# A change to a kernel

A Trainium2 kernel in raw Bass. Each change is traced through the code before it is run; then its result is given, and at the end why.

## The inputs

From the reference program:

~~~python
D_MODEL = 1024
BATCH = 1
SEQ = 512
DEPTH = 2
MIX_WIDTH = D_MODEL
MLA_HEADS = 8
MLA_NOPE_DIM = 64
MLA_ROPE_DIM = 32
MLA_V_DIM = 64
MLA_Q_LORA = 384
MLA_KV_LORA = 256
MLA_WIDTH = MLA_HEADS * MLA_V_DIM
ROPE_THETA = 10000.0
Q_BLOCK = 128
CONV_CH = MIX_WIDTH - MLA_WIDTH
CONV_GROUPS = 8
CONV_K = 31
IN_COLS = MLA_Q_LORA + MLA_KV_LORA + MLA_ROPE_DIM + 2 * CONV_CH
D_FF = 2816
FFN_CONV_K = 3
EPS = 1e-6
DEPTH_2 = 1
HEAD_DIM = 64
N_HEADS = D_MODEL // HEAD_DIM
NSA_HEADS = N_HEADS // 2
SWA_HEADS = N_HEADS - NSA_HEADS
NSA_KV = 2
NSA_GROUP = NSA_HEADS // NSA_KV
SWA_KV = 2
SWA_GROUP = SWA_HEADS // SWA_KV
MIX_WIDTH_2 = (NSA_HEADS + SWA_HEADS) * HEAD_DIM
SWA_WINDOW = 128
NSA_WINDOW = 512
CMP_LEN = 32
CMP_STRIDE = 16
CMP_HIDDEN = 256
SLC_BLOCK = 64
SLC_TOPK = 16
NSA_BRANCHES = 3
BAND_QBLOCK = 128
SLC_QCHUNK = 64
CONV_WIDTH = 3
RMS_EPS = 1e-6
NEG = -1e30
BIG = 1e9
IN_WIDTH = int(sum(IN_SIZES))
IN_SPLITS = [int(v) for v in np.cumsum(IN_SIZES)[:-1]]
def setup_inputs(seed=0):
    out = dict(first_inputs(seed))
    for name, value in second_inputs(seed + 1).items():
        if name != "x":
            out[name + "_2"] = value
    return out
def setup_inputs(seed=0):
    import zlib
    import numpy as np
    out = dict(_drawn_inputs(seed))
    spreads = {}
    factors = {'g_mix': 5.745,
     'g_q': 8.0,
     'g_kv': 8.0,
     'g_conv_ln': 4.236,
     'b_conv_ln': 3.011,
     'g_ffn': 3.615,
     'b_dw_ffn': 2.997,
     'swa_sinks_2': 5.153,
     'conv_b_2': 3.495,
     'b_dw_conv': 3.233}
    for name, (base, spread) in spreads.items():
        noise = np.random.default_rng([zlib.crc32(name.encode()), seed]).standard_normal(out[name].shape)
        drawn = base * np.exp(spread * noise) if base else spread * noise
        out[name] = __import__('jax').numpy.asarray(drawn.astype(out[name].dtype))
    for name, factor in factors.items():
        out[name] = (out[name] * factor).astype(out[name].dtype)
    return out
~~~

## The kernel

This version passes the check below. Parts that the changes do not touch are left out, as marked.

~~~python
import concourse.bass as bass
from concourse import mybir
from contextlib import ExitStack, contextmanager
import numpy as np
P = 128
D, SEQ, DEPTH = 1024, 512, 2
KD = D // P
NT = SEQ // P
EPS = 1e-6
H, NOPE, ROPE, VD = 8, 64, 32, 64
HQ = NOPE + ROPE
QL, KVL = 384, 256
KQ, KKV = QL // P, KVL // P
# ... lines 14 to 18 left out
FF = 2816
KF = FF // P
RAW = 4
SPL = 2
# ... lines 23 to 30 left out
SLABS = S_DN + 4 * KD
GROUPS = SLABS // RAW
# ... lines 33 to 36 left out
Q_O = Q_VAR + KD + 1
Q_DN = Q_O + KD + 1
# ... lines 39 to 56 left out
LCOLS = 384
# ... lines 58 to 61 left out
C2_APRE, C2_APOST, C2_NSA, C2_SWA, C2_FPRE, C2_FPOST, C2_FIN, C2_BFFN = (
# ... lines 63 to 75 left out
S2_DN = S2_UP + 2 * KF
G2 = DEPTH * GROUPS
SC_CMP, SC_SLC, SC_WIN, SC_SWA = range(4)
PAIRS = H2 // 2
UNITS = [(b, c, t) for c in range(PAIRS) for t in range(NT) for b in (SC_SLC, SC_WIN)] + \
    [(SC_SWA, c, t) for c in range(PAIRS) for t in range(NT)]
U_NSA = 2 * PAIRS * NT
# ... lines 83 to 87 left out
K_EYE, K_SWAP, K_DIAG, K_PREV, K_CMP, K_ROWV, K_INVF, K_TURN, K_SIGN, K_COS, K_SIN = (
    0, 128, 256, 384, 512, 512 + NT * NC, 637, 638, 639, 640, 1152)
KCOLS = 1664
class Tally:
    def __init__(self, sem, before, per):
        self.sem, self.before, self.per = sem, before, per
    def at(self, layer, n):
        return layer * self.per + (n + self.before)
class Link:
    def __init__(self, eng, sem):
        self.eng, self.sem, self.base, self.n, self.total = eng, sem, 0, 0, 0
# ... lines 99 to 104 left out
    def loop(self, trips, per):
        outer, before = self.base + self.n, self.total
# ... lines 107 to 111 left out
def build(nc, A, out):
# ... lines 113 to 115 left out
    with ctx:
# ... lines 117 to 121 left out
        H_HI = -(-nc.sbuf_base // 32) * 32
# ... lines 123 to 128 left out
        cols = sb("cols", [P, C2 + LCOLS])
        lc = sb("lc", [P, LCOLS])
        ones = sb("ones", [P, P])
        epsc = sb("epsc", [P, 1])
        r_in = sb("r_in", [P, NT])
        trig = sb("trig", [P, SEQ])
        tz = sb("tz", [P, 4, SEQ])
        ssq = sb("ssq", [P, SEQ])
        sq = sb("sq", [P, SEQ])
        rstd = sb("rstd", [P, 2, SEQ])
        zr = sb("zr", [P, 2, SEQ])
# ... lines 140 to 150 left out
        eye = const[:, K_EYE:K_EYE + P]
# ... lines 152 to 154 left out
        def at(name, shape, off, dt=f32):
            n = int(np.prod(shape[1:])) * 4
            assert off + n <= ARENA, (name, off + n)
            return nc.alloc_sbuf_tensor_at(name, shape, dt, offset=A0 + off)
        KB = 1024
        x_in = at("x_in", [P, NT, D], 0)
        rows = at("rows", [P, 9, P], 16 * KB)
        pos_i = at("pos_i", [P, SEQ], 24 * KB, i32)
        ang = at("ang", [P, SEQ], 26 * KB)
        turns = at("turns", [P, SEQ], 28 * KB)
# ... lines 165 to 171 stand in the diff
        c_lo = at("c_lo", [P, KQ + KKV, SEQ], 20 * KB, f32r)
        pr = at("pr", [P, 3, SEQ], 10 * KB)
        pt = at("pt", [P, 2, SEQ], 20 * KB)
        qT = at("qT", [P, H, SEQ], 30 * KB)
        kT = at("kT", [P, H, SEQ], 46 * KB)
# ... lines 177 to 181 left out
        a_hi = at("a_hi", [P, KF, SEQ], 0, f32r)
        a_lo = at("a_lo", [P, KF, SEQ], 44 * KB, f32r)
# ... lines 184 to 189 left out
        ct_all = at("ct_all", [P, PAIRS, NT, 2, P], 38 * KB)
        yw = at("yw", [P, PAIRS, SEQ], 38 * KB)
        yn = at("yn", [P, PAIRS, SEQ], 74 * KB)
# ... lines 193 to 197 left out
        pt2 = at("pt2", [P, 2, 2 * NT, P], 66 * KB)
        cs = at("cs", [P, 2, H2 * NC], 28 * KB)
        mix = at("mix", [P, KD, SEQ], 68 * KB)
        hid = at("hid", [P, 4, 2 * NC], 84 * KB)
        kcT = at("kcT", [P, 2 * NC], 85 * KB)
# ... lines 203 to 214 stand in the diff
            return Tally(sem(name), before, per)
        hi_ready = tally("hi_ready", 0, SLABS)
        lo_ready = tally("lo_ready", RAW, SLABS)
        slab_used = tally("slab_used", 0, SLABS)
        loaded = [sem(f"loaded{i}") for i in range(3)]
        rows_ready = [sem(f"rows_ready{i}") for i in range(DEPTH + 1)]
# ... lines 221 to 228 left out
        x_done = tally("x_done", KD, 2 * KD)
        ssq_done = tally("ssq_done", 0, Q_DN)
        stat_done = tally("stat_done", 0, 6)
        rstd_done = tally("rstd_done", 0, 5)
# ... lines 233 to 265 left out
        u_lo = tally("u_lo", 0, KC)
        z1_done = tally("z1_done", 0, 2 * KF)
        zr_done = tally("zr_done", 0, 2 * KF)
        z_done = tally("z_done", 4, 2 * KF)
        g_done = tally("g_done", 0, KF)
# ... lines 271 to 276 stand in the diff
        rc_done = tally("rc_done")
        sw_done = tally("sw_done")
        rope_done = tally("rope_done")
        v2_done, gate_done = tally("v2_done"), tally("gate_done")
        w2_ready, sinks_ready = sem("w2_ready"), sem("sinks_ready")
        vg_ready = [sem(f"vg_ready{i}") for i in range(RAW)]
# ... lines 283 to 322 left out
        def split_aps(g, n0):
# ... lines 324 to 327 left out
            if n0 == S_UQ - 1:
                src = lambda a, b: lambda w: w[:, n0 % w.shape[1], 0:KD * P].rearrange("p (k o n) -> p k o n", k=KD, o=1)[
                    :, :, :, a:b].to_broadcast([P, KD, 2, b - a])
                dst = lambda a, b: lambda w: w[:, n0 % w.shape[1], 0:KD * P].rearrange("p (k z h n) -> p k z h n", k=KD, z=2, h=2)[
# ... lines 332 to 334 left out
            if S_UQ <= n0 < S_UKV:
                src = lambda a, b: lambda w: w[:, n0 % w.shape[1], 0:KQ * 2 * HQ].rearrange("p (k h n) -> p k h n", k=KQ, h=2)[:, :, :, a:b]
                dst = lambda o, n, a, b: lambda w: w[:, n0 % w.shape[1], 0:KQ * 2 * P].rearrange("p (k n) -> p k n", k=KQ)[
# ... lines 338 to 344 left out
        def _(sp):
            def load(g, n0, dst, src):
                if n0 not in JOINED or isinstance(g, int):
                    sp.wait_ge(lo_ready.sem, g * RAW + (n0 + (n0 + 1 in JOINED and not isinstance(g, int)) - RAW + 1 + lo_ready.before))
                sp.dma_start(dst, src).then_inc(raw_ready[n0 % RAW], 16)
# ... lines 350 to 357 left out
            sp.dma_start(pos_i[:, :], A["positions"].to_broadcast([P, SEQ])).then_inc(loaded[2], 16)
            sp.dma_start(const[:, :], A["consts"]).then_inc(loaded[0], 16)
            sp.dma_start(x_in[:, :, :], A["x"][0].rearrange("(t p) d -> p t d", p=P)).then_inc(loaded[1], 16)
            sp.wait_ge(fixed_p.sem, 1)
            for b in range(1, DEPTH + 1):
                for dst, src in ROWS[b]:
                    sp.dma_start(dst, src).then_inc(rows_ready[b], 16)
            sp.dma_start(sinks[:, :], A["swa_sinks_2"].to_broadcast([P, H2])).then_inc(sinks_ready, 16)
            with sp.Fori(0, DEPTH) as L:
# ... lines 367 to 387 left out
                with sp.Fori(0, KD // 2) as i:
                    load_down(g + i * 2, S_DN, i, d_dn, L * KF)
            for i, (_, _, c) in enumerate(T_ORDER):
                load(G2, i, slot(i, KD, P), d_in2[:, :, c:c + P])
            for i in range(KD // VG_K):
                to, of = slot(S2_V + i, VG_K, VG), d_in2[:, i * VG_K:(i + 1) * VG_K, :]
                (o0, c0, n0), *more = VG_COLS
                load(G2, S2_V + i, to[:, :, o0:o0 + n0], of[:, :, c0:c0 + n0])
                for o, c, n in more:
                    sp.dma_start(to[:, :, o:o + n], of[:, :, c:c + n]).then_inc(vg_ready[(S2_V + i) % RAW], 16)
            sp.wait_ge(x_done.sem, x_done.at(DEPTH, 0))
            for dst, t in ((w2k[:, :, 0:HD2], 0), (w2k[:, :, HD2:], 0), (w2v[:, :, :], 1)):
                sp.dma_start(dst, A["cmp_w2_2"][0, t].rearrange("(m p) n -> p m n", p=P)).then_inc(w2_ready, 16)
            for t in range(2):
                for q in range(JS // 4):
                    load(G2, S2_CMP + t * (JS // 4) + q, slot(S2_CMP + t * (JS // 4) + q, 4, CHID),
                         A["cmp_w1_2"][0, t].rearrange("(j p) n -> p j n", p=P)[:, 4 * q:4 * q + 4, :])
            for m in range(KD):
                load(G2, S2_O + m, slot(S2_O + m, KD, P), d_out2[:, :, m * P:(m + 1) * P])
            with sp.Fori(0, KF // 2) as i:
# ... lines 408 to 416 stand in the diff
            def mm3(o, w, m, start, stop):
                (wh, wl), (mh, ml) = w, m
                mm(o, wh, mh, start=start, stop=False)
                mm(o, wh, ml, start=False, stop=False)
                return mm(o, wl, mh, start=False, stop=stop)
            def slab_ready(g, n0):
                pe.wait_ge(lo_ready.sem, g * RAW + (n0 + 1 + lo_ready.before))
            def sums(L, n_ready, n_free):
                pe.wait_ge(ssq_done.sem, ssq_done.at(L, n_ready - 1))
                if n_free is not None:
                    pe.wait_ge(rstd_done.sem, rstd_done.at(L, n_free))
                mm(STAT[:, :], ones[:, :], ssq[:, :], start=True, stop=False)
                pe.wait_ge(ssq_done.sem, ssq_done.at(L, n_ready))
                mm(STAT[:, :], ones[:, :], sq[:, :], start=False, stop=True).then_inc(stat_done.sem, 1)
            def sums_ring(n_free, use):
                pe.wait_ge(rstd_done.sem, rstd_done.at(N, n_free))
# ... lines 433 to 444 left out
            for c in range(KD):
                if c >= 4:
                    pe.wait_ge(x_done.sem, c - 3)
                for t in range(NT):
                    last = nc.tensor.transpose(bank[c % 4][:, t * P:(t + 1) * P], x_in[:, t, c * P:(c + 1) * P], eye)
# ... lines 450 to 452 left out
            mm(STAT[:, :], ones[:, :], spread[:, :, :].rearrange("p t n -> p (t n)"), start=True, stop=True).then_inc(stat_done.sem, 1)
            for b in range(1, DEPTH + 1):
                turn_rows(b)
            def up_slab(g, L, i, s, s0, order, k0, between=None):
                slab_ready(g, s0 + s)
                pe.wait_ge(z_done.sem, z_done.at(L, i * 4 + (s - 3)))
                w = parts(s0 + s, KD, P)
                for n, k in enumerate(order):
                    if k0 is not None:
                        pe.wait_ge(op_lo.sem, op_lo.at(L, k0 + n + 1))
                    last = mm3(bank[s][:, :], (w[0][:, k, :], w[1][:, k, :]), (h_hi[:, k, :], h_lo[:, k, :]),
                               n == 0, n == KD - 1)
                last.then_inc(slab_used.sem, 1)
# ... lines 466 to 472 stand in the diff
                    if s % 4 == 0:
                        pe.wait_ge(x_done.sem, x_done.at(L, i * 2 + (xn + m - 1)))
                    kk = sum(DN_K[:s % 4])
                    pe.wait_ge(al_done.sem, al_done.at(L, kk + DN_K[s % 4]))
                    w = parts(s0 + s, DN_K[s % 4], P)
                    for k in range(DN_K[s % 4]):
# ... lines 479 to 484 stand in the diff
                    slab_ready(g, S_IN + i)
                    if i >= 7:
                        was, wj = IN_ORDER[i - 7]
                        if was in "ag":
                            pe.wait_ge(u_done.sem, u_done.at(L, wj + 1))
# ... lines 490 to 497 left out
                    last.then_inc(slab_used.sem, 1)
                    if i == I_CQ:
                        sums(L, Q_CQ, 1)
                    if i == I_CKV:
                        sums(L, Q_CKV, 2)
                pe.wait_ge(c_copy.sem, c_copy.at(L, KQ + KKV))
                for j in range(H // 2):
# ... lines 505 to 517 left out
                    last.then_inc(slab_used.sem, 1)
# ... lines 519 to 521 left out
                for i in range(H // 2):
# ... lines 523 to 529 left out
                    last.then_inc(kp_done.sem if i < H // 2 - 1 else slab_used.sem, 1)
# ... lines 531 to 546 left out
                for t in range(NT):
                    tok = slice(t * P, (t + 1) * P)
# ... lines 549 to 553 left out
                    last.then_inc(vp_done.sem if t < NT - 1 else slab_used.sem, 1)
# ... lines 555 to 662 left out
            for i in range(KD // VG_K):
                slab_ready(G2, S2_V + i)
                w = parts(S2_V + i, VG_K, VG)
                for t in range(NT):
                    tok = slice(t * P, (t + 1) * P)
# ... lines 668 to 764 left out
            def values2(u):
# ... lines 766 to 770 left out
                tok = slice(t * P, (t + 1) * P)
# ... lines 772 to 778 left out
                if b == SC_SWA and t == 0:
                    pe.wait_ge(y_done.sem, y_done.at(N, max(PAIRS - 1, PAIRS + c)))
# ... lines 781 to 807 left out
            for m in range(2):
                out_part(m, PAIRS, KD).then_inc(slab_used.sem, 1)
            for m in range(2, KD):
                slab_ready(G2, S2_O + m)
                pe.wait_ge(mix_done.sem, m - 1)
                out_part(m, 0, KD).then_inc(slab_used.sem, 1)
            sums(N, 2 * (PAIRS + 1) + KD + 1, 4)
            pe.wait_ge(rstd_done.sem, rstd_done.at(N, 5))
            w = [parts(S2_UP + s, KD, P) for s in range(2)]
            for s in range(2):
                slab_ready(G2, S2_UP + s)
                pe.wait_ge(z_done.sem, z_done.at(N, s - 3))
            for k in range(KD):
                pe.wait_ge(xsq_done.sem, KD + k + 1)
                last = mm(STAT[:, :], ones[:, :], xsq[:, k % 4, :], start=k == 0, stop=k == KD - 1)
                last.then_inc(xsq_used.sem if k < KD - 1 else stat_done.sem, 1)
                pe.wait_ge(op_lo.sem, op_lo.at(N, 2 * KD + k + 1))
                for s in range(2):
                    last = mm3(bank[s][:, :], (w[s][0][:, k, :], w[s][1][:, k, :]), (h_hi[:, k, :], h_lo[:, k, :]),
                               k == 0, k == KD - 1)
                    if k == KD - 1:
                        last.then_inc(slab_used.sem, 1)
            for s in range(2, 4):
# ... lines 831 to 849 stand in the diff
            link = Link(act, act_link)
            act.wait_ge(fixed_p.sem, 1)
            for dst, src in ROWS[0]:
                act.dma_start(dst, src).then_inc(rows_ready[0], 16)
            def split(L, g, n0):
                act.wait_ge(raw_ready[n0 % RAW], (g + (n0 // RAW + 1)) * 16)
                if isinstance(g, int) and g == G2 and S2_V <= n0 < S2_CMP:
                    act.wait_ge(vg_ready[n0 % RAW], 16 * (len(VG_COLS) - 1))
                if not isinstance(g, int) and S_UKV <= n0 < S_O:
                    act.wait_ge(ukv_ready[n0 - S_UKV], (L + 1) * 16)
                if n0 >= SPL:
                    act.wait_ge(slab_used.sem, g * RAW + (n0 - SPL + 1))
                for dst, src in split_aps(g, n0):
                    last = A_(dst(w_hi), src(raw), ACT.Copy)
                last.then_inc(hi_ready.sem, 1)
            def log_exp_table():
                nc.scalar.preload_act_table_set("natural_log_exp_and_others")
            def inv_root(L, n_stat, n, width, table=False):
                if table:
                    log_exp_table()
                act.wait_ge(stat_done.sem, stat_done.at(L, n_stat))
                link(A_(rstd[:, n % 2, :], STAT[:, :], ACT.Ln, bias=epsc[:, :], scale=1.0 / width))
                A_(rstd[:, n % 2, :], rstd[:, n % 2, :], ACT.Exp, scale=-0.5).then_inc(rstd_done.sem, 1)
            def op_high(L, n, dst, c):
                act.wait_ge(op_f.sem, op_f.at(L, n + 1))
                A_(dst, tz[:, c % 4, :], ACT.Copy).then_inc(op_hi.sem, 1)
            def col_rows(b, n_turn):
                act.wait_ge(setup_t.sem, n_turn)
                A_(cols[:, b * LCOLS:(b + 1) * LCOLS], bank[4 + b][:, 0:LCOLS], ACT.Copy).then_inc(cols_done.sem, 1)
# ... lines 879 to 885 left out
            for t in range(NT):
                if t >= 1:
                    act.wait_ge(in_done.sem, t)
                A_(sq_in[:, :], x_in[:, t, :], ACT.Square, accum_out=r_in[:, t:t + 1]).then_inc(in_done.sem, 1)
            act.wait_ge(in_done.sem, NT)
            link(A_(r_in[:, :], r_in[:, :], ACT.Ln, bias=epsc[:, :], scale=1.0 / D))
            A_(r_in[:, :], r_in[:, :], ACT.Exp, scale=-0.5).then_inc(in_done.sem, 1)
# ... lines 893 to 897 left out
            A_(lc[:, :], cols[:, 0:LCOLS], ACT.Copy).then_inc(lc_done.sem, 1)
            def up(g, L, i, s0, c_w1, c_b, fn):
                for j in range(2):
                    for s in (2 * j, 2 * j + 1):
                        split(L, g, s0 + s + SPL)
                        act.wait_ge(zr_done.sem, zr_done.at(L, i * 4 + (s + 1)))
# ... lines 904 to 906 left out
                        A_(tz[:, s, :], zr[:, s % 2, :], ACT.Identity, bias=c_b(ch), scale=c_w1(ch)).then_inc(z1_done.sem, 1)
                    act.wait_ge(z_done.sem, z_done.at(L, i * 4 + (2 * j + 1)))
                    A_(tz[:, 2 * j, :], tz[:, 2 * j, :], fn).then_inc(g_done.sem, 1)
                    act.wait_ge(af_done.sem, af_done.at(L, i * 2 + (j + 1)))
                    A_(a_hi[:, bass.ds(i * 2 + j, 1), :], tz[:, 2 * j + 1:2 * j + 2, :], ACT.Copy).then_inc(ah_done.sem, 1)
            with link.loop(DEPTH, 5) as L:
# ... lines 913 to 915 left out
                for i, (kind, j) in enumerate(IN_ORDER):
                    split(L, g, S_IN + i + SPL)
                    if kind in "gc":
                        act.wait_ge(slab_used.sem, g * RAW + (S_IN + i + 1))
                    if kind == "g":
# ... lines 921 to 923 left out
                        A_(tz[:, j % 2, :], bank[i % 7][:, :], ACT.Sigmoid).then_inc(sig_done.sem, 1)
                        if j == KC - 1:
                            log_exp_table()
                    if kind == "c":
                        A_(craw[:, j, :], bank[i % 7][:, :], ACT.Copy).then_inc(c_copy.sem, 1)
# ... lines 929 to 939 left out
                for j in range(H // 2):
                    split(L, g, S_UQ + j + SPL)
                    act.wait_ge(slab_used.sem, g * RAW + (S_UQ + j + 1))
# ... lines 943 to 1014 left out
                A_(lc[:, :], cols[:, bass.ds((L + 1) * LCOLS, LCOLS)], ACT.Copy).then_inc(lc_done.sem, 1)
                inv_root(L, 7, 0, D, table=True)
            N = DEPTH
            def squares_ring(nx, use, high=None):
                for c in range(KD):
                    act.wait_ge(x_done.sem, x_done.at(N, nx + c + 1))
                    if c >= 4:
                        act.wait_ge(xsq_used.sem, use * (KD - 1) + c - 3)
                    A_(xsq[:, c % 4, :], x[:, c, :], ACT.Square).then_inc(xsq_done.sem, 1)
# ... lines 1024 to 1029 left out
            def step2(n0):
                split(N, G2, n0 + SPL)
                act.wait_ge(slab_used.sem, G2 * RAW + n0 + 1)
            for i, (kind, j, _) in enumerate(T_ORDER):
# ... lines 1034 to 1036 left out
                dst = vc_raw[:, :] if kind == "vc" else tz[:, (i - 1) % 2, :]
                A_(dst, bank[i % 4][:, :], ACT.Copy, scale=HD2 ** -0.5 if kind[0] == "q" else 1.0).then_inc(rc_done.sem, 1)
                if i in (4, 5):
                    t = i - 4
                    act.wait_ge(xe_f.sem, t + 1)
                    A_(xe_hi[:, t, :, :], xe[:, t, :, :], ACT.Copy).then_inc(xe_h.sem, 1)
            for i in range(KD // VG_K):
                step2(S2_V + i)
            for t in range(NT):
                A_(v2[:, t, 0:2 * P], bank[t][:, 0:2 * P], ACT.Copy).then_inc(v2_done.sem, 1)
                A_(v2[:, t, 2 * P:3 * P], bank[t][:, 2 * P + NG:VG], ACT.Copy).then_inc(v2_done.sem, 1)
# ... lines 1048 to 1054 left out
            for t in range(2):
                act.wait_ge(hid_t.sem, t + 1)
                for m in range(2):
                    A_(hid[:, 2 * t + m, :], bank[2 + t][:, m * 64:m * 64 + 2 * NC], ACT.Copy).then_inc(hid_done.sem, 1)
            act.wait_ge(kv_mm.sem, 1)
            A_(kcT[:, :], bank[4][:, 0:2 * NC], ACT.Copy).then_inc(kv_done.sem, 1)
            act.wait_ge(kv_mm.sem, 2)
            A_(vcn[0:NC, :], bank[5][0:NC, 0:KV2 * HD2], ACT.Copy).then_inc(kv_done.sem, 1)
            for t in range(NT + 1):
                if t < NT:
                    act.wait_ge(cs_sub.sem, t + 1)
                    A_(cs[:, t % 2, :], cs[:, t % 2, :], ACT.Exp).then_inc(cs_exp.sem, 1)
                if t >= 1:
                    for e in range(2):
                        act.wait_ge(ct_mm.sem, 2 * (t - 1) + e + 1)
                        A_(ct_all[0:NC, 2 * e:2 * e + 2, t - 1, :, :],
                           CT_B[e][0:NC, :].rearrange("p (c e n) -> p c e n", c=2, e=2), ACT.Copy).then_inc(ct_done.sem, 1)
            for s in range(len(UNITS) + 2):
# ... lines 1073 to 1082 left out
                if s >= 2:
# ... lines 1084 to 1088 left out
                    for j in range(0, n, 2):
# ... lines 1090 to 1092 left out
                        A_(pt2[:, u % 2, 2 * j:2 * j + w, :], bank[4 + hv % 2][:, 0:w * P].rearrange("p (k n) -> p k n", n=P),
                           ACT.Copy).then_inc(pt_done.sem, 1)
                if s == U_NSA + 6:
                    inv_root(N, 3, 0, H2 * HD2)
                if 0 <= s - (U_NSA + 7) < PAIRS:
                    c = s - (U_NSA + 7)
                    op_high(N, KD + c, h_hi[:, c, :], c)
            inv_root(N, 4, 1, H2 * HD2)
            for c in range(PAIRS):
                op_high(N, KD + PAIRS + c, h_hi[:, PAIRS + c, :], c)
            for m in range(KD):
                step2(S2_O + m)
                A_(mix[:, m, :], bank[m % 2][:, :], ACT.Copy).then_inc(mix_done.sem, 1)
            inv_root(N, 5, 0, D)
            squares_ring(KD, 1, 2 * KD)
            inv_root(N, 6, 0, D)
            nc.scalar.preload_act_table(ACT.Gelu_apprx_tanh)
            with act.Fori(0, KF // 2) as i:
                up(i + G2, N, i, S2_UP, lambda ch: cols[:, bass.ds(ch + C2_W2, 1)],
                   lambda ch: cols[:, bass.ds(ch + C2_BFFN, 1)], ACT.Gelu_apprx_tanh)
# ... lines 1113 to 1125 stand in the diff
            link = Link(dve, dve_link)
            def col(c):
                return lc[:, c:c + 1]
            def split(g, n0):
                dve.wait_ge(hi_ready.sem, g * RAW + (n0 + 1))
                for dst, src in split_aps(g, n0):
                    last = v.tensor_tensor(dst(w_lo), src(raw), dst(w_hi).bitcast(f32), ALU.subtract)
                last.then_inc(lo_ready.sem, 1)
            def op_gen(L, n0, count, src, gcol, rn, hi, lo, before=None):
                for c in range(count + 1):
                    if c < count:
                        if before:
                            before(c)
                        if c >= 4:
                            dve.wait_ge(op_lo.sem, op_lo.at(L, n0 + c - 3))
                        v.scalar_tensor_tensor(tz[:, c % 4, :], src[:, c, :], gcol(c), rstd[:, rn(c), :],
                                               ALU.mult, ALU.mult).then_inc(op_f.sem, 1)
# ... lines 1143 to 1146 left out
            for n in range(RAW):
                v.memset(tz[:, n, :], 0.0).then_inc(lo_ready.sem, 1)
# ... lines 1149 to 1157 left out
            v.tensor_copy(eye_b[:, :], eye).then_inc(fixed.sem, 1)
# ... lines 1159 to 1173 left out
            for c in range(KD):
                dve.wait_ge(setup_t.sem, 1 + c + 1)
                v.tensor_copy(x[:, c, :], bank[c % 4][:, :]).then_inc(x_done.sem, 1)
            dve.wait_ge(in_done.sem, NT + 1)
            v.tensor_tensor(spread[:, :, :], eye.rearrange("p (o n) -> p o n", o=1).to_broadcast([P, NT, P]),
                            r_in[:, :].rearrange("p (t o) -> p t o", o=1).to_broadcast([P, NT, P]), ALU.mult).then_inc(spread_done.sem, 1)
# ... lines 1180 to 1182 left out
            v.tensor_scalar(trig[:, :], trig[:, :], const[:, K_SIGN:K_SIGN + 1], None, ALU.mult).then_inc(trig_done.sem, 1)
            dve.wait_ge(trig_done.sem, 1)
            dve.wait_ge(stat_done.sem, 1)
            v.tensor_copy(rstd[:, 0, :], STAT[:, :]).then_inc(rstd_done.sem, 1)
            def up(g, L, i, s0, shifts, tap, n_root):
                for j in range(2):
                    for s in (2 * j, 2 * j + 1):
                        dve.wait_ge(slab_used.sem, g * RAW + (s0 + s + 1))
                        if s == 0:
                            dve.wait_ge(rstd_done.sem, rstd_done.at(L, n_root))
                        v.tensor_tensor(zr[:, s % 2, :], bank[s][:, :], rstd[:, 0, :], ALU.mult).then_inc(zr_done.sem, 1)
                        split(g, s0 + s + SPL)
                        dve.wait_ge(z1_done.sem, z1_done.at(L, i * 4 + (s + 1)))
                        ch = i * 2 + (j + (s % 2) * KF)
                        for n, sh in enumerate(shifts):
                            a, b = max(0, -sh), SEQ - max(0, sh)
                            ins = v.scalar_tensor_tensor(tz[:, s, a:b], zr[:, s % 2, a + sh:b + sh], tap(n, ch), tz[:, s, a:b],
                                                         ALU.mult, ALU.add)
                            if n == 0:
                                link(ins)
# ... lines 1203 to 1206 left out
                    v.tensor_tensor(tz[:, 2 * j + 1, :], tz[:, 2 * j, :], tz[:, 2 * j + 1, :], ALU.mult).then_inc(af_done.sem, 1)
                    dve.wait_ge(ah_done.sem, ah_done.at(L, i * 2 + (j + 1)))
                    v.tensor_tensor(a_lo[:, bass.ds(i * 2 + j, 1), :], tz[:, 2 * j + 1:2 * j + 2, :],
                                    a_hi[:, bass.ds(i * 2 + j, 1), :].bitcast(f32), ALU.subtract).then_inc(al_done.sem, 1)
            def down2(g, i, splits):
                for s in range(8):
# ... lines 1213 to 1221 stand in the diff
                dve.wait_ge(rstd_done.sem, rstd_done.at(L, 1))
                v.memset(u_pad[:, :, 0:PAD], 0.0)
                v.memset(u_pad[:, :, PAD + SEQ:], 0.0)
                op_gen(L, 0, KD, x, lambda c: col(C_GMIX + c), lambda c: 0, h_hi, h_lo)
                taps = [0]
                def conv(n, upto=KC * TAPS):
                    for idx in range(taps[0], min(taps[0] + n, upto)):
# ... lines 1229 to 1231 left out
                        if k == 0:
                            dve.wait_ge(u_done.sem, u_done.at(L, c + 1))
                            ins = v.tensor_scalar(cacc[:, c, :], src, wc, col(C_BCONV + c), ALU.mult, ALU.add)
                        else:
                            dve.wait_ge(tap_done.sem, tap_done.at(L, TAP_ORDER.index((c, k - 1)) + 1))
                            ins = v.scalar_tensor_tensor(cacc[:, c, :], src, wc, cacc[:, c, :], ALU.mult, ALU.add)
                        ins.then_inc(tap_done.sem, 1)
                    taps[0] = min(taps[0] + n, max(upto, taps[0]))
                for i, (kind, j) in enumerate(IN_ORDER):
                    split(g, S_IN + i + SPL)
                    if kind == "g":
                        dve.wait_ge(sig_done.sem, sig_done.at(L, j + 1))
                        v.tensor_tensor(u_pad[:, j, PAD:PAD + SEQ], bank[(i - 1) % 7][:, :], tz[:, j % 2, :],
                                        ALU.mult).then_inc(u_done.sem, 1)
                    if kind == "r":
                        dve.wait_ge(slab_used.sem, g * RAW + (S_IN + i + 1))
# ... lines 1248 to 1250 left out
                        v.tensor_tensor(kT[64:96, 0, :], tz[0:32, 2, :], tz[0:32, 3, :], ALU.add).then_inc(kr_done.sem, 1)
                    if i == I_CQ + 1:
                        dve.wait_ge(rstd_done.sem, rstd_done.at(L, 2))
# ... lines 1254 to 1256 left out
                    elif i == I_CKV + 2:
                        dve.wait_ge(rstd_done.sem, rstd_done.at(L, 3))
# ... lines 1259 to 1264 left out
                for j in range(H // 2):
                    split(g, S_UQ + j + SPL)
                    dve.wait_ge(slab_used.sem, g * RAW + (S_UQ + j + 1))
# ... lines 1268 to 1270 left out
                    for e in range(2):
                        r = slice(e * ROPE, (e + 1) * ROPE)
                        v.tensor_tensor(qT[64:96, 2 * j + e, :], tz[r, 2, :], tz[r, 3, :], ALU.add).then_inc(qr_done.sem, 1)
                    dve.wait_ge(qr_done.sem, qr_done.at(L, 2 * (j + 1)))
                split(g, S_UKV + SPL)
                def attend(s):
# ... lines 1277 to 1287 left out
                    if 4 <= s < ST + 4:
# ... lines 1289 to 1292 left out
                        v.tensor_scalar(y[:, t, h * VD:(h + 1) * VD], O_B[q % 2][:, 0:VD], rinv[:, q % 4:q % 4 + 1], None,
                                        ALU.mult).then_inc(y_done.sem, 1)
# ... lines 1295 to 1309 left out
                for c in range(KC):
                    v.scalar_tensor_tensor(cacc[:, c, :], STAT[:, :], -1.0 / CCH, cacc[:, c, :], ALU.mult, ALU.add).then_inc(cen_done.sem, 1)
# ... lines 1312 to 1314 left out
                dve.wait_ge(rstd_done.sem, rstd_done.at(L, 4))
                for c in range(KC):
                    v.scalar_tensor_tensor(cacc[:, c, :], cacc[:, c, :], col(C_GLN + c), rstd[:, 1, :],
                                           ALU.mult, ALU.mult).then_inc(ln_done.sem, 1)
                for c in range(KC):
                    dve.wait_ge(u_hi.sem, u_hi.at(L, c + 1))
                    v.tensor_tensor(uq[:, c, 1, :], tz[:, c, :], uq[:, c, 0, :].bitcast(f32), ALU.subtract).then_inc(u_lo.sem, 1)
# ... lines 1322 to 1420 left out
            def cmp_back(t):
# ... lines 1422 to 1430 left out
                v.tensor_tensor(sc, sc, coef[:, e].rearrange("p (h o) -> p h o", o=1).to_broadcast([P, H2, NC]),
                                ALU.mult).then_inc(coef_done.sem, 1)
# ... lines 1433 to 1438 left out
            def evict(c):
                if c < PAIRS:
                    last_unit, src, dst = 2 * NT * (c + 1) - 1, bank[6 + c % 2], yn[:, c, :]
                else:
                    last_unit, src, dst = U_NSA + NT * (c - PAIRS + 1) - 1, bank[6], yw[:, c - PAIRS, :]
                dve.wait_ge(o_done.sem, o_done.at(N, last_unit + 1))
                v.tensor_copy(dst, src[:, :]).then_inc(y_done.sem, 1)
            def op_first(n, src, gcol, rn, slot):
                v.scalar_tensor_tensor(tz[:, slot, :], src, cols[:, gcol:gcol + 1], rstd[:, rn, :],
                                       ALU.mult, ALU.mult).then_inc(op_f.sem, 1)
            def op_low(n, c, slot):
                dve.wait_ge(op_hi.sem, op_hi.at(N, n + 1))
                v.tensor_tensor(h_lo[:, c, :], tz[:, slot, :], h_hi[:, c, :].bitcast(f32), ALU.subtract).then_inc(op_lo.sem, 1)
            for s in range(len(UNITS) + 4):
# ... lines 1453 to 1463 left out
                if 1 <= s <= len(UNITS):
# ... lines 1465 to 1470 left out
                    link(v.reciprocal(ri, rsum[:, st:st + 2]))
                    if b != SC_SWA:
                        g0 = t * NG + 6 * c + (1 if b == SC_SLC else 2)
                        link(v.tensor_tensor(ri, ri, gates[:, g0:g0 + 4:3], ALU.mult))
                    for e in range(2):
                        o = pr2[:, u % 3, e, 0:n]
                        v.tensor_scalar(o, o, rinv[:, st + e:st + e + 1], None, ALU.mult).then_inc(r_done.sem, 1)
                c = s - (U_NSA + 7)
                if 0 <= c <= PAIRS:
                    if c == 0:
                        dve.wait_ge(rstd_done.sem, rstd_done.at(N, 3))
                    if c < PAIRS:
                        op_first(KD + c, yn[:, c, :], C2_NSA + c, 0, c)
                    if c >= 1:
                        op_low(KD + c - 1, c - 1, c - 1)
            dve.wait_ge(rstd_done.sem, rstd_done.at(N, 4))
            dve.wait_ge(op_lo.sem, op_lo.at(N, KD + PAIRS))
            op_gen(N, KD + PAIRS, PAIRS, yw, lambda c: cols[:, C2_SWA + c:C2_SWA + c + 1], lambda c: 1,
# ... lines 1489 to 1504 stand in the diff
                    if i >= 2:
                        dve.wait_ge(x_done.sem, x_done.at(N, KD + i - 1))
                    v.scalar_tensor_tensor(tz[:, i % 2, :], mix[:, i, :], cols[:, C2_APOST + i:C2_APOST + i + 1], rstd[:, 0, :],
                                           ALU.mult, ALU.mult).then_inc(op2.sem, 1)
                    op2.before += 1
                if 1 <= i <= KD:
                    dve.wait_ge(op2.sem, op2.before - (i < KD))
                    v.tensor_tensor(x[:, i - 1, :], x[:, i - 1, :], tz[:, (i - 1) % 2, :], ALU.add).then_inc(x_done.sem, 1)
                if i >= 3:
                    c = i - 3
                    dve.wait_ge(op_hi.sem, op_hi.at(N, 2 * KD + c + 1))
                    v.tensor_tensor(h_lo[:, c, :], tz[:, 2 + c % 2, :], h_hi[:, c, :].bitcast(f32), ALU.subtract).then_inc(op_lo.sem, 1)
                if 2 <= i <= KD + 1:
                    c = i - 2
                    dve.wait_ge(x_done.sem, x_done.at(N, KD + c + 1))
                    if c >= 2:
                        dve.wait_ge(op_lo.sem, op_lo.at(N, 2 * KD + c - 1))
                    v.tensor_scalar(tz[:, 2 + c % 2, :], x[:, c, :], cols[:, C2_FPRE + c:C2_FPRE + c + 1], None,
                                    ALU.mult).then_inc(op_f.sem, 1)
            with link.loop(KF // 2, 4) as i:
                up(i + G2, N, i, S2_UP, (-2, -1), lambda n, ch: cols[:, bass.ds(ch + (C2_W0, C2_W1)[n], 1)], 6)
# ... lines 1526 to 1533 stand in the diff
            link = Link(pool, pool_link)
            p.memset(rows[:, :, :], 0.0).then_inc(fixed_p.sem, 1)
            def zero(L, stat):
                if stat is not None:
                    pool.wait_ge(stat_done.sem, stat_done.at(L, stat))
                one = ones[:, 0:1].to_broadcast([P, SEQ])
                p.tensor_tensor(ssq[:, :], one, one, ALU.subtract).then_inc(ssq_done.sem, 1)
            def square(chunk, n):
                pool.wait_ge(ssq_done.sem, n)
                link(p.tensor_tensor(sq[:, :], chunk, chunk, ALU.mult))
                p.tensor_tensor(ssq[:, :], ssq[:, :], sq[:, :], ALU.add).then_inc(ssq_done.sem, 1)
            def square_last(chunk, n):
                pool.wait_ge(ssq_done.sem, n)
                p.tensor_tensor(sq[:, :], chunk, chunk, ALU.mult).then_inc(ssq_done.sem, 1)
            def squares(L, n0, count, chunk, ready, stat):
                zero(L, stat)
# ... lines 1550 to 1565 stand in the diff
                squares(L, Q_CKV - KKV, KKV, lambda c: craw[:, KQ + c, :],
                        lambda c: pool.wait_ge(c_copy.sem, c_copy.at(L, KQ + c + 1)), 2)
                squares(L, Q_VAR - KC, KC, lambda c: cacc[:, c, :],
# ... lines 1569 to 1582 stand in the diff
        "cmp_w2_2", "swa_sinks_2", "ffn_pre_norm_2", "ffn_post_norm_2", "w_up_2", "conv_w_2", "conv_b_2",
        "w_down_2"]
def constants():
    k = np.zeros((P, KCOLS), np.float32)
    r = np.arange(P)
    k[:, K_EYE:K_EYE + P] = np.eye(P)
# ... lines 1589 to 1620 left out
~~~

## The check

Each version is built for the chip and then run in the instruction-level simulator with its race detector on. The run must end, and the outputs must be finite and agree with the reference within bounds. A version can fail by a data race, a semaphore race, a deadlock, NaN or inf, wrong values, a read of memory that it has not written, or a refusal by the build. The simulator fills memory that was never written with NaN and refuses most reads of bytes that still belong to an earlier tile.

## Change 1, to the kernel above

~~~diff
--- before.py
+++ after.py
@@ -165,7 +165,6 @@
         sq_in = at("sq_in", [P, D], 30 * KB)
         spread = at("spread", [P, NT, P], 34 * KB)
         xsq = at("xsq", [P, 4, SEQ], 54 * KB)
-        x_out = at("x_out", [P, NT, D], 0)
         craw = at("craw", [P, KQ + KKV, SEQ], 0)
         y = at("y", [P, NT, H * VD], 0)
         c_hi = at("c_hi", [P, KQ + KKV, SEQ], 10 * KB, f32r)
@@ -203,12 +202,15 @@
         vcn = at("vcn", [P, KV2 * HD2], 85 * KB + 512)
         w2k = at("w2k", [P, 2, 2 * HD2], 86 * KB)
         w2v = at("w2v", [P, 2, HD2], 87 * KB)
-        mixf = nc.alloc_sbuf_tensor_at("mixf", [P, KD, SEQ], f32, offset=H_HI)
+        mixg = nc.alloc_sbuf_tensor_at("mixg", [P, KD, SEQ], f32, offset=H_HI)
+        x_out = nc.alloc_sbuf_tensor_at("x_out", [P, NT, D], f32, offset=H_HI + KD * SEQ * 4)
         bank = [ctx.enter_context(nc.psum_tensor(f"bank{i}", [P, SEQ], f32)) for i in range(8)]
         STAT = bank[7]
         C_B, CT_B = ((bank[4], bank[5]), (bank[2], bank[3])), (bank[6], bank[7])
         S2_B = ((bank[0], bank[1]), (bank[2], bank[3]))
         S_B, T_B, O_B, Y_B = (bank[4], bank[5]), (bank[6], bank[0]), (bank[1], bank[2]), bank[3]
+        OUT_B = ((0, 1), (2, 3), (4, 6), (0, 1))
+        OUT_T = ((1, 4), (2, 5), (3, 6), (7, 8))
         UQ_B, K_B, V_B = ((0, 1), (2, 3), (4, 5), (0, 6)), (4, 2), (0, 1, 3, 6)
         raw_ready = [sem(f"raw_ready{i}") for i in range(RAW)]
         def tally(name, before=0, per=0):
@@ -271,6 +273,8 @@
         af_done = tally("af_done", 0, KF)
         ah_done = tally("ah_done", 0, KF)
         al_done = tally("al_done", 2, KF)
+        xt_t, xt_done = tally("xt_t"), tally("xt_done")
+        mixg_done, last_sq, col_stat, col_root = tally("mixg_done"), tally("last_sq"), tally("col_stat"), tally("col_root")
         out_t = tally("out_t")
         out_c = tally("out_c")
         stored = sem("stored")
@@ -408,9 +412,11 @@
                 load_up(i + G2, S2_UP, i, d_up2, 0)
             with sp.Fori(0, KD // 2) as i:
                 load_down(i * 2 + G2, S2_DN, i, d_dn2, 0)
-            sp.wait_ge(out_c.sem, 2 * NT)
-            sp.dma_start(out[0].rearrange("(t p) d -> p t d", p=P), x_out[:, :, :]).then_inc(stored, 16)
-            sp.wait_ge(stored, 16)
+            for t in range(NT):
+                for b in range(2):
+                    sp.wait_ge(out_c.sem, 2 * t + b + 1)
+                    sp.dma_start(out[0, t * P:(t + 1) * P, b * SEQ:(b + 1) * SEQ], x_out[:, t, b * SEQ:(b + 1) * SEQ]).then_inc(stored, 16)
+            sp.wait_ge(stored, 2 * NT * 16)
         @block.tensor
         def _(pe):
             mm = nc.tensor.matmul
@@ -466,7 +472,7 @@
             def up(g, L, i, s0, order):
                 for s in range(4):
                     up_slab(g, L, i, s, s0, order, None)
-            def down(g, L, i, s0, xn):
+            def down(g, L, i, s0, xn, behind=None):
                 for s in range(8):
                     m = s // 4
                     slab_ready(g, s0 + s)
@@ -479,6 +485,8 @@
                         last = mm3(bank[4 + m][:, :], (w[0][:, k, :], w[1][:, k, :]),
                                    (a_hi[:, kk + k, :], a_lo[:, kk + k, :]), kk + k == 0, kk + k == KF - 1)
                     last.then_inc(slab_used.sem, 1)
+                    if behind:
+                        behind(s)
             with pe.Fori(0, DEPTH) as L:
                 g = L * GROUPS
                 for i, (kind, j) in enumerate(IN_ORDER):
@@ -831,19 +839,43 @@
                 up_slab(G2, N, 0, s, S2_UP, range(KD), None)
             with pe.Fori(1, KF // 2) as i:
                 up(i + G2, N, i, S2_UP, range(KD))
-            with pe.Fori(0, KD // 2) as i:
+            with pe.Fori(0, KD // 2 - 1) as i:
                 down(i * 2 + G2, N, i, S2_DN, 2 * KD)
-            sums(N, 2 * (PAIRS + 1) + 2 * (KD + 1), 6)
+            def turn_x(n):
+                t, b = divmod(n, 2)
+                if n >= 4:
+                    pe.wait_ge(xt_done.sem, n - 3)
+                for c in range(4):
+                    last = nc.tensor.transpose(bank[n % 4][:, c * P:(c + 1) * P], x[:, 4 * b + c, t * P:(t + 1) * P], eye)
+                last.then_inc(xt_t.sem, 1)
+            pe.wait_ge(x_done.sem, x_done.at(N, 2 * KD))
+            pe.wait_ge(zr_done.sem, zr_done.at(N, 2 * KF))
+            down(G2 + KD - 2, N, KD // 2 - 1, S2_DN, 2 * KD, lambda s: turn_x(s))
+            pe.wait_ge(xt_done.sem, 2 * NT)
+            def turn_mix(t, c):
+                return nc.tensor.transpose(bank[OUT_B[t][c // 4]][:, c % 4 * P:(c % 4 + 1) * P], mixg[:, c, t * P:(t + 1) * P], eye)
+            pe.wait_ge(mixg_done.sem, KD - 1)
+            for t in range(NT - 1):
+                for c in range(KD - 1):
+                    last = turn_mix(t, c)
+                    if c == 3:
+                        last.then_inc(out_t.sem, 1)
+            pe.wait_ge(ssq_done.sem, ssq_done.at(N, 2 * (PAIRS + 1) + 2 * (KD + 1) - 1))
+            pe.wait_ge(rstd_done.sem, rstd_done.at(N, 6))
+            pe.wait_ge(last_sq.sem, 1)
             for t in range(NT):
-                for c in range(KD):
-                    if t == 0:
-                        pe.wait_ge(x_done.sem, x_done.at(DEPTH, 3 * KD + c + 1))
-                    if c % 4 == 0 and t >= 1:
-                        pe.wait_ge(out_c.sem, 2 * (t - 1) + c // 4 + 1)
-                    last = nc.tensor.transpose(bank[c // 4][:, (c % 4) * P:(c % 4 + 1) * P],
-                                               x[:, c, t * P:(t + 1) * P], eye)
-                    if c % 4 == 3:
-                        last.then_inc(out_t.sem, 1)
+                tok = slice(t * P, (t + 1) * P)
+                mm(STAT[:, t:t + 1], ssq[:, tok], ones[:, 0:1], start=True, stop=False)
+                last = mm(STAT[:, t:t + 1], tz[:, 3, tok], ones[:, 0:1], start=False, stop=True)
+            last.then_inc(col_stat.sem, 1)
+            pe.wait_ge(mixg_done.sem, KD)
+            for t in range(NT - 1):
+                turn_mix(t, KD - 1).then_inc(out_t.sem, 1)
+            pe.wait_ge(out_c.sem, 2)
+            for c in range(KD):
+                last = turn_mix(NT - 1, c)
+                if c % 4 == 3:
+                    last.then_inc(out_t.sem, 1)
         @block.scalar
         def _(act):
             A_ = nc.scalar.activation
@@ -1113,13 +1145,17 @@
             with act.Fori(0, KD // 2 - 1) as i:
                 for s in range(8):
                     split(N, i * 2 + G2, S2_DN + s + SPL)
-            for s in range(8 - SPL):
-                split(N, G2 + KD - 2, S2_DN + s + SPL)
-            inv_root(N, 7, 0, D, table=True)
-            for t in range(NT):
-                for b in range(2):
-                    act.wait_ge(out_t.sem, 2 * t + b + 1)
-                    A_(x_out[:, t, b * SEQ:(b + 1) * SEQ], bank[b][:, :], ACT.Copy).then_inc(out_c.sem, 1)
+            for s in range(8):
+                if s < 8 - SPL:
+                    split(N, G2 + KD - 2, S2_DN + s + SPL)
+                act.wait_ge(xt_t.sem, s + 1)
+                A_(x_out[:, s // 2, s % 2 * SEQ:(s % 2 + 1) * SEQ], bank[s % 4][:, :], ACT.Copy).then_inc(xt_done.sem, 1)
+            log_exp_table()
+            act.wait_ge(x_done.sem, x_done.at(N, 3 * KD))
+            A_(tz[:, 3, :], zr[:, 1, :], ACT.Square).then_inc(last_sq.sem, 1)
+            act.wait_ge(col_stat.sem, 1)
+            link(A_(r_in[:, :], STAT[:, 0:NT], ACT.Ln, bias=epsc[:, :], scale=1.0 / D))
+            A_(r_in[:, :], r_in[:, :], ACT.Exp, scale=-0.5).then_inc(col_root.sem, 1)
         @block.vector
         def _(dve):
             v = nc.vector
@@ -1213,9 +1249,14 @@
                     if s < splits:
                         split(g, S2_DN + s + SPL)
                     if s % 4 == 3:
+                        m = s // 4
                         dve.wait_ge(slab_used.sem, g * RAW + (S2_DN + s + 1))
-                        dst = mixf[:, bass.ds(i * 2 + s // 4, 1), :].rearrange("p a n -> p (a n)")
-                        v.tensor_copy(dst, bank[4 + s // 4][:, :]).then_inc(x_done.sem, 1)
+                        dve.wait_ge(ssq_done.sem, ssq_done.at(N, i * 2 + (2 * (PAIRS + 1) + KD + 1 + m)))
+                        v.tensor_copy(zr[:, m, :], bank[4 + m][:, :]).then_inc(x_done.sem, 1)
+                        dst = mixg[:, bass.ds(i * 2 + m, 1), :].rearrange("p a n -> p (a n)")
+                        dve.wait_ge(x_done.sem, x_done.at(N, i * 2 + (2 * KD + m + 1)))
+                        v.tensor_scalar(dst, zr[:, m, :], cols[:, bass.ds(i * 2 + (m + C2_FPOST), 1)], None, ALU.mult)\
+                            .then_inc(mixg_done.sem, 1)
             with link.loop(DEPTH, 1 + H // 2 + 2 * KF) as L:
                 g = L * GROUPS
                 dve.wait_ge(lc_done.sem, lc_done.at(L, 1))
@@ -1489,16 +1530,6 @@
                    h_hi[:, PAIRS:, :], h_lo[:, PAIRS:, :])
             for m in range(KD):
                 split(G2, S2_O + m + SPL)
-            def add_normed(src, gcol, nx):
-                for c in range(KD + 1):
-                    if c < KD:
-                        v.scalar_tensor_tensor(tz[:, c % 2, :], src[:, c, :], cols[:, gcol + c:gcol + c + 1], rstd[:, 0, :],
-                                               ALU.mult, ALU.mult).then_inc(op2.sem, 1)
-                        op2.before += 1
-                    if c >= 1:
-                        dve.wait_ge(op2.sem, op2.before - (c < KD))
-                        v.tensor_tensor(x[:, c - 1, :], x[:, c - 1, :], tz[:, (c - 1) % 2, :], ALU.add).then_inc(x_done.sem, 1)
-                        dve.wait_ge(x_done.sem, x_done.at(N, nx + c))
             dve.wait_ge(rstd_done.sem, rstd_done.at(N, 5))
             for i in range(KD + 3):
                 if i < KD:
@@ -1526,8 +1557,12 @@
             with dve.Fori(0, KD // 2 - 1) as i:
                 down2(i * 2 + G2, i, 8)
             down2(G2 + KD - 2, KD // 2 - 1, 8 - SPL)
-            dve.wait_ge(rstd_done.sem, rstd_done.at(N, 7))
-            add_normed(mixf, C2_FPOST, 3 * KD)
+            dve.wait_ge(col_root.sem, 1)
+            for t in range(NT):
+                for b in range(2):
+                    dve.wait_ge(out_t.sem, OUT_T[t][b])
+                    o = x_out[:, t, b * SEQ:(b + 1) * SEQ]
+                    v.scalar_tensor_tensor(o, bank[OUT_B[t][b]][:, :], r_in[:, t:t + 1], o, ALU.mult, ALU.add).then_inc(out_c.sem, 1)
         @block.gpsimd
         def _(pool):
             p = nc.gpsimd
@@ -1550,16 +1585,15 @@
                 for c in range(count):
                     ready(c)
                     (square if c < count - 1 else square_last)(chunk(c), ssq_done.at(L, n0 + c))
-            def squares_down(L, src, stat, n0, nx):
+            def squares_down(L, chunk, stat, n0, nx, last):
                 zero(L, stat)
                 with link.loop(KD // 2 - 1, 2) as i:
                     for m in range(2):
                         pool.wait_ge(x_done.sem, x_done.at(L, i * 2 + (nx + m + 1)))
-                        square(src[:, bass.ds(i * 2 + m, 1), :].rearrange("p a n -> p (a n)"),
-                               ssq_done.at(L, i * 2 + (n0 + m)))
-                for c in range(KD - 2, KD):
+                        square(chunk(i, m), ssq_done.at(L, i * 2 + (n0 + m)))
+                for c in range(KD - 2, KD - (not last)):
                     pool.wait_ge(x_done.sem, x_done.at(L, nx + c + 1))
-                    (square if c < KD - 1 else square_last)(src[:, c, :], ssq_done.at(L, n0 + c))
+                    (square if c < KD - 1 else square_last)(chunk(KD // 2 - 1, c % 2), ssq_done.at(L, n0 + c))
             pool.wait_ge(fixed.sem, 1)
             with link.loop(DEPTH, KQ + KKV + KC + 2 * KD - 5) as L:
                 squares(L, Q_CQ - KQ, KQ, lambda c: craw[:, c, :], lambda c: pool.wait_ge(c_copy.sem, c_copy.at(L, c + 1)), 1)
@@ -1569,14 +1603,14 @@
                         lambda c: pool.wait_ge(cen_done.sem, cen_done.at(L, c + 1)), 3)
                 squares(L, Q_O - KD, KD, lambda c: x[:, O_ORDER[c], :],
                         lambda c: pool.wait_ge(x_done.sem, x_done.at(L, c + 1)), 5)
-                squares_down(L, x, 6, Q_DN - KD, KD)
+                squares_down(L, lambda i, m: x[:, bass.ds(i * 2 + m, 1), :].rearrange("p a n -> p (a n)"), 6, Q_DN - KD, KD, True)
             N = DEPTH
             squares(N, 1, PAIRS, lambda c: yn[:, c, :], lambda c: pool.wait_ge(y_done.sem, y_done.at(N, c + 1)), 1)
             squares(N, PAIRS + 2, PAIRS, lambda c: yw[:, c, :],
                     lambda c: pool.wait_ge(y_done.sem, y_done.at(N, PAIRS + c + 1)), 3)
             n_mix = 2 * (PAIRS + 1)
             squares(N, n_mix + 1, KD, lambda c: mix[:, c, :], lambda c: pool.wait_ge(mix_done.sem, c + 1), 4)
-            squares_down(N, mixf, 5, n_mix + KD + 2, 2 * KD)
+            squares_down(N, lambda i, m: zr[:, m, :], 5, n_mix + KD + 2, 2 * KD, False)
 _INS = ["x", "positions", "g_mix", "w_in", "g_q", "w_uq", "g_kv", "w_ukv", "w_dw_conv", "b_dw_conv", "g_conv_ln",
         "b_conv_ln", "w_o", "g_ffn", "w_up", "w_dw_ffn", "b_dw_ffn", "w_down", "g_final", "w_in_2", "w_out_2",
         "attn_pre_norm_2", "attn_post_norm_2", "nsa_out_norm_2", "swa_out_norm_2", "cmp_pos_2", "cmp_w1_2",
~~~

### Trace

1. Inventory, in diff order.
- `x_out` leaves arena offset 0 for `H_HI + KD * SEQ * 4`. `mixf` becomes `mixg` at `H_HI`.
- New tables `OUT_B`, `OUT_T`; new tallies `xt_t, xt_done, mixg_done, last_sq, col_stat, col_root`.
- SP: eight stores of [128, 512], each behind `out_c`.
- PE: three looped `down` calls and one peeled call with `turn_x` behind each slab; then `mixg` transposes and column statistics in `STAT[:, t:t + 1]`.
- ACT: copies to `x_out` interleaved with the last splits, a Square into `tz[:, 3, :]`, a root into `r_in`.
- DVE: `down2` evicts into `zr[:, m, :]`, then scales into `mixg`; `add_normed` and `rstd_done` 7 go; a final fused multiply-add per half row.
- Pool: `squares_down` takes a chunk function and can skip the last chunk.

2. Memory. `mixg` covers 16 KiB from `H_HI`, as `mixf` did; `x_out` takes the next 16 KiB. The lines that lay out `h_hi` and `h_lo` are left out; the size fits a following [P, 8, 512] `h_lo`. Could an `x_out` write hit operands still read? The first ACT copy waits `xt_t` 1, set by a transpose issued after all `up` matmuls. The Trainium skill's TensorE page says matmuls complete in program order, so those reads are over. The `a_hi`/`a_lo` arena is no longer touched by `x_out`.

3. `zr` as a two-slot ring. Here `PAIRS` is 4 (four head pairs), so `n_mix` = 10. Pool's zero for this phase makes `ssq_done` 20 relative to N, and square c raises it to 21 + c. The DVE copy of chunk c waits `i*2 + (10 + 8 + 1 + m)` = 19 + c. Chunk 0 waits 19 (all mix squares done); chunk 2 waits 21, which is square 0; chunk 7 waits 26, which is square 5, the last reader of slot 1 on Pool. `square` links its multiply before the add that increments, so the read is finished.

4. Does the DVE's own multiply still read `zr[:, m, :]` when copy c + 2 writes it? Its `mixg_done` is not waited by DVE. Before multiply c + 1, though, DVE waits `x_done` of copy c + 1, which was issued after multiply c. ScalarE and VectorE queues are strict FIFO, and `split` already signals several DVE instructions through its last one. Copy c + 2 comes after that wait. For chunks 0 and 1 the earlier readers are the taps and ACT's Identity: the former precede `af_done`, then the `ah_done` wait; the latter is met by `z1_done`.

5. Read after write inside `down2`: the multiply waits `x_done.at(N, i * 2 + (2 * KD + m + 1))`. Chunk 0 gives 17, chunk 7 gives 24; the copies produce exactly those. The `cols[:, bass.ds(...)]` scalar has the same form as the `up` taps, and the tensor input is SBUF.

6. Bank reuse in `down`. Peeled trip, i = 3, m = 0: wait x_done 6 + 16 - 1 = 21, the copy of chunk 4 out of bank 4. At m = 1 the wait is 22, chunk 5 out of bank 5. The copy is still the instruction that reads the bank. Slab group `G2 + KD - 2` = G2 + 6 follows i*2 = 0, 2, 4.

7. `turn_x` on banks 0 to 3. Their last readers are DVE's `zr` multiplies; PE waits `zr_done.at(N, 2 * KF)` = 44, equal to 11 trips of four. `x` is final at `x_done.at(N, 16)`. n = 4 reuses bank 0 after `xt_done` 1; n = 7 waits 4.

8. Is there a cycle among PE, ACT and DVE? ACT at s = 0 splits slab 2 (needs slab 0 used), waits `xt_t` 1, copies. PE at slab 1 needs a split made before this block. At slab 4 PE needs ACT's split from s = 2, and that follows `xt_t` 2, long since given. `turn_x(4)` needs only ACT s = 0. Slab 7 needs the split of s = 5, whose preceding ACT wait is `xt_t` 5. DVE splits at s before waiting the slab; at s = 3 it waits Pool, which waits only `x_done` of earlier chunks. Everything points backwards.

9. Mix transposes. PE waits `xt_done` 8, so banks 0 to 3 are free. `mixg_done` 7 means chunk 6 left bank 4. Bank 6 was last used in the attention phase, and its `yw` eviction precedes `mix`. Bank 5, still holding chunk 7, is not a target. For t = 0, 1, 2 the c = 3 transposes give `out_t` 1, 2, 3; the c = 7 ones give 4, 5, 6; t = 3 gives 7, 8. `OUT_T` is (1,4), (2,5), (3,6), (7,8), which agrees.

10. Could DVE read a bank while PE writes it? DVE first waits `col_root`. Its reads of banks 0, 2, 4 are complete banks, while PE's remaining c = 7 writes go to 1, 3, 6, each read only after 4, 5, 6. PE writes banks 0 and 1 again after `out_c` 2, the two reads of t = 0. ACT alone touches bank 7 after `col_stat`. No collision appears.

11. Column statistics. `lhsT = ssq[:, tok]` [128, 128] against `ones[:, 0:1]` yields the sum over partitions for token t*128 + p at partition p. Each `start=True` clears written bits of the bank, but earlier columns are already closed and keep their data. PE waits `ssq_done` 10 + 18 - 1 = 27 = 21 + 6: chunks 0 to 6. Pool's tail is `range(6, 7)`, using `square` and slot `zr[:, 0, :]`. For the layers `last` is True and the range is 6, 7 as before. Chunk 7 is ACT's Square of `zr[:, 1, :]` after x_done 24, and no copy overwrites the slot later.

12. `tz[:, 3, :]` was last read for `a_hi` and `a_lo`; `al_done` leads to PE, `slab_used`, DVE, x_done 24, so ACT's write is ordered. `STAT` is free by `rstd_done.at(N, 6)`. The Ln is linked before the Exp; the old `r_in` readers are far upstream. Square runs after the log/exp table load, and the kernel already uses Square between such roots.

13. Final arithmetic: PSUM times `r_in[:, t]` plus `x_out`, in place. One PSUM input, one SBUF input: legal. `x_out` from ACT is ordered through `xt_done` 8 on PE and then `out_t`, and through `col_root`. The formula is x + g·mix·rstd, the same as the removed `add_normed`. The first half of each row is chunks 0 to 3 in both transposes.

14. Tail: `out_c` runs 1 to 8 in store order; `stored` reaches 8·16 = 128, the waited total. No wait on `rstd_done` 7 or `stat_done` 7 remains in the printed lines.

15. Weighing: nothing found leads to a failure. The riskiest new access is the DVE copy into `zr[:, m, :]` against Pool's square and DVE's multiply; `ssq_done.at(N, i * 2 + (2 * (PAIRS + 1) + KD + 1 + m))` closes the first, the x_done wait of the preceding chunk the second. Remaining doubt lies in the hidden layout after `H_HI`. The forecast is a pass.

Verdict before the run: it passes the check (chance of passing: 85 in 100).

### Result

The version passed the check.

## Why change 1 passed

A near version failed with a data race:

~~~text
PsumBankConflict: PSUM bank conflict (core 0): Activation READ(bank5) and the earlier DVE READ(bank5) both use PSUM bank 5, partitions 0-31, and nothing orders them: the earlier instruction is DVE instruction #2017 and engine Activation is only synchronized with DVE instructions through #2015.
Prior Instruction I-9957 : DVE TensorCopy wait:S[ssq_done]>=86 out=[dt.float32@zr_set+512:[[1024, 128], [1, 512]]] in=[dt.float32@bank5_set:[[512, 128], [1, 512]]]  update:S[x_done]++1
[cut]
~~~

From that version to this one:

~~~diff
--- before.py
+++ after.py
@@ -856,5 +856,4 @@
                 return nc.tensor.transpose(bank[OUT_B[t][c // 4]][:, c % 4 * P:(c % 4 + 1) * P], mixg[:, c, t * P:(t + 1) * P], eye)
             pe.wait_ge(mixg_done.sem, KD - 1)
-            pe.wait_ge(x_done.sem, x_done.at(N, 3 * KD - 1))
             for t in range(NT - 1):
                 for c in range(KD - 1):
@@ -1153,6 +1152,6 @@
                 A_(x_out[:, s // 2, s % 2 * SEQ:(s % 2 + 1) * SEQ], bank[s % 4][:, :], ACT.Copy).then_inc(xt_done.sem, 1)
             log_exp_table()
-            act.wait_ge(slab_used.sem, G2 * RAW + S2_DN + 4 * KD)
-            A_(tz[:, 3, :], bank[5][:, :], ACT.Square).then_inc(last_sq.sem, 1)
+            act.wait_ge(x_done.sem, x_done.at(N, 3 * KD))
+            A_(tz[:, 3, :], zr[:, 1, :], ACT.Square).then_inc(last_sq.sem, 1)
             act.wait_ge(col_stat.sem, 1)
             link(A_(r_in[:, :], STAT[:, 0:NT], ACT.Ln, bias=epsc[:, :], scale=1.0 / D))
@@ -1253,9 +1252,10 @@
                         m = s // 4
                         dve.wait_ge(slab_used.sem, g * RAW + (S2_DN + s + 1))
-                        dst = mixg[:, bass.ds(i * 2 + m, 1), :].rearrange("p a n -> p (a n)")
-                        v.tensor_scalar(dst, bank[4 + m][:, :], cols[:, bass.ds(i * 2 + (m + C2_FPOST), 1)], None, ALU.mult)\
-                            .then_inc(mixg_done.sem, 1)
                         dve.wait_ge(ssq_done.sem, ssq_done.at(N, i * 2 + (2 * (PAIRS + 1) + KD + 1 + m)))
                         v.tensor_copy(zr[:, m, :], bank[4 + m][:, :]).then_inc(x_done.sem, 1)
+                        dst = mixg[:, bass.ds(i * 2 + m, 1), :].rearrange("p a n -> p (a n)")
+                        dve.wait_ge(x_done.sem, x_done.at(N, i * 2 + (2 * KD + m + 1)))
+                        v.tensor_scalar(dst, zr[:, m, :], cols[:, bass.ds(i * 2 + (m + C2_FPOST), 1)], None, ALU.mult)\
+                            .then_inc(mixg_done.sem, 1)
             with link.loop(DEPTH, 1 + H // 2 + 2 * KF) as L:
                 g = L * GROUPS
~~~

The easiest place to break was bank 5 after the last slab. Both ACT, for the last sum of squares, and DVE, for the eviction, need chunk 7. The near version let both read `bank[5]`: ACT waited on `slab_used` only, which orders it after PE but not against DVE. The message names the pair: an Activation READ of bank 5 against DVE #2017, the TensorCopy from bank 5 to `zr` with `ssq_done` >= 86, while Activation was synchronized only through #2015.

Here ACT runs `A_(tz[:, 3, :], zr[:, 1, :], ACT.Square)` behind `act.wait_ge(x_done.sem, x_done.at(N, 3 * KD))`. That is relative count 24, which the chunk 7 copy gives. ACT no longer touches bank 5, and the wait orders its SBUF read after the copy's write.

In `down2` the copy now comes first, and the `mixg` multiply reads `zr` behind its own `x_done` wait. So `mixg_done` 7 also implies that the chunk 6 copy has left bank 4, and PE needs no separate `x_done` wait before its transposes.

The deciding rule is in the message and in the Trainium skill's PSUM page: two engines on one bank and quadrant must be ordered, reads against reads included.

The trace in hindsight. The forecast was right. Step 11 decided it: the Square reads `zr[:, 1, :]` "after x_done 24". Step 9 closed bank 4 through `mixg_done` 7. The trace did not rank the ACT and DVE meeting over chunk 7 as the main risk; step 15 chose the `zr` ring.

Step 14 is false where it says "No wait on rstd_done 7 or stat_done 7 remains in the printed lines". `inv_root(L, 7, 0, D, table=True)` remains in the layer loop and waits `stat_done.at(L, 7)`; only the call for N is gone.

Steps 2 and 15 rested on the left-out layout after `H_HI`, and step 9's account of bank 6 rested partly on left-out attention lines. The pass settles both for the simulator. The chip was not run.

To carry over. When a change gives a second engine its own use of a matmul result, check that the two engines' PSUM reads are ordered with each other and not only with the matmul, or that one of them reads an SBUF copy behind the copy's semaphore.
